# Order of the deferred K and V projections for chunks 1 and 2, interleaved with the start of the attention loop

A Trainium2 kernel in Tile, reviewed for correctness before it was run.

## The reference

~~~python
import jax, jax.numpy as jnp
from jax import lax
import numpy as np
D_MODEL = 1024
BATCH = 1
SEQ = 1024
DEPTH = 2
DEC_BATCH = 8
DEC_SEQ = 1
PAST_LEN = 1024
PAGE_SIZE = 128
N_META = 16
N_A = DEPTH // 2
N_B = DEPTH - N_A
POOL_WINDOWS = (2, 4, 8, 16)
N_POOL_GROUPS = len(POOL_WINDOWS)
POOL_GC = D_MODEL // N_POOL_GROUPS
MAX_POOL = max(POOL_WINDOWS)
POOL_STATE = MAX_POOL - 1
HEAD_DIM = 64
N_HEADS = D_MODEL // HEAD_DIM
N_KV_HEADS = 4
GROUP = N_HEADS // N_KV_HEADS
KV_DIM = N_KV_HEADS * HEAD_DIM
WINDOW = 128
BLOCK = 128
ATTN_SCALE = HEAD_DIM ** -0.5
D_FF = 2816
CONV_W = 3
ALPHA = (2.0 * DEPTH) ** 0.25
BETA = (8.0 * DEPTH) ** -0.25
LN_EPS = 1e-5
NEG = -1e30
kernel_name = "yoco_pool_swa_sink_convffn_step"
def layer_norm(x, g, b):
    xf = x.astype(jnp.float32)
    mu = jnp.mean(xf, axis=-1, keepdims=True)
    var = jnp.mean(jnp.square(xf - mu), axis=-1, keepdims=True)
    y = (xf - mu) * lax.rsqrt(var + LN_EPS) * g.astype(jnp.float32) + b.astype(jnp.float32)
    return y.astype(x.dtype)
def pool_mixer(xs, w_pool, scale):
    L = xs.shape[1]
    xf = xs.astype(jnp.float32)
    cs = jnp.pad(jnp.cumsum(xf, axis=1), ((0, 0), (MAX_POOL, 0), (0, 0)))
    t = jnp.arange(L)
    parts = []
    for gi, w in enumerate(POOL_WINDOWS):
        ch = slice(gi * POOL_GC, (gi + 1) * POOL_GC)
        win = cs[:, MAX_POOL:MAX_POOL + L, ch] - cs[:, MAX_POOL - w:MAX_POOL - w + L, ch]
        cnt = jnp.minimum(w, t + 1).astype(jnp.float32)[None, :, None]
        parts.append(win / cnt - xf[..., ch])
    d = jnp.stack(parts, axis=2).astype(xs.dtype)
    y = jnp.einsum('blgc,gce->blge', d, w_pool).reshape(xs.shape)
    return y * scale
def conv_ffn(xs, prefix, w_in, conv_w, conv_b, w_out):
    S = xs.shape[1]
    gu = xs @ w_in
    g, u = gu[..., :D_FF], gu[..., D_FF:]
    gp = jnp.concatenate([prefix.astype(g.dtype), g], axis=1)
    c = conv_b
    for k in range(CONV_W):
        c = c + gp[:, k:k + S] * conv_w[k]
    h = jax.nn.silu(c) * u
    return h @ w_out, gp[:, -(CONV_W - 1):]
def sink_attention(q, k, v, mask, sinks):
    s = jnp.einsum('...qkgd,...skd->...kgqs', q, k).astype(jnp.float32) * ATTN_SCALE
    s = jnp.where(mask, s, NEG)
    sink = sinks.astype(jnp.float32).reshape(N_KV_HEADS, GROUP, 1, 1)
    m = jnp.maximum(jnp.max(s, axis=-1, keepdims=True), sink)
    e = jnp.exp(s - m)
    den = jnp.sum(e, axis=-1, keepdims=True) + jnp.exp(sink - m)
    p = (e / den).astype(v.dtype)
    return jnp.einsum('...kgqs,...skd->...qkgd', p, v)
def band_blocks(t, pad):
    B = t.shape[0]
    t = jnp.pad(t, ((0, 0), (pad, 0), (0, 0), (0, 0)))
    nb = t.shape[1] // BLOCK
    t = t.reshape(B, nb, BLOCK, N_KV_HEADS, HEAD_DIM)
    prev = jnp.pad(t[:, :-1], ((0, 0), (1, 0), (0, 0), (0, 0), (0, 0)))
    return jnp.concatenate([prev, t], axis=2)
def band_mask(nb, pad):
    n = jnp.arange(nb)[:, None, None]
    i = jnp.arange(BLOCK)[None, :, None]
    j = jnp.arange(2 * BLOCK)[None, None, :]
    qp = n * BLOCK + i
    kp = (n - 1) * BLOCK + j
    return (kp <= qp) & (qp - kp < WINDOW) & (kp >= pad)
def swa_prompt(x, k_band, v_band, mask, pad, w_q, b_q, sinks, w_o, b_o):
    B, L, _ = x.shape
    q = (x @ w_q + b_q).reshape(B, L, N_KV_HEADS, GROUP, HEAD_DIM)
    q = jnp.pad(q, ((0, 0), (pad, 0), (0, 0), (0, 0), (0, 0)))
    Lp = L + pad
    q = q.reshape(B, Lp // BLOCK, BLOCK, N_KV_HEADS, GROUP, HEAD_DIM)
    o = sink_attention(q, k_band, v_band, mask[None, :, None, None], sinks)
    o = o.reshape(B, Lp, N_HEADS * HEAD_DIM)[:, pad:]
    return o @ w_o + b_o
def swa_sample(x, k_all, v_all, mask, w_q, b_q, sinks, w_o, b_o):
    DB, S, _ = x.shape
    q = (x @ w_q + b_q).reshape(DB, S, N_KV_HEADS, GROUP, HEAD_DIM)
    o = sink_attention(q, k_all, v_all, mask[None, None, None], sinks)
    return o.reshape(DB, S, N_HEADS * HEAD_DIM) @ w_o + b_o
def setup_inputs(seed: int = 0) -> dict:
    key = jax.random.key(seed)
    ks = jax.random.split(key, 26)
    nrm = jax.random.normal
    f32 = jnp.float32
    kv_col_scale = jnp.concatenate([jnp.ones((KV_DIM,), f32), jnp.full((KV_DIM,), BETA, f32)])
    return {
        "x_prompt": nrm(ks[0], (BATCH, SEQ, D_MODEL), f32),
        "x_sample": nrm(ks[1], (DEC_BATCH, DEC_SEQ, D_MODEL), f32),
        "state_pool": nrm(ks[2], (N_A, DEC_BATCH, POOL_STATE, D_MODEL), f32),
        "state_conv": nrm(ks[3], (DEPTH, DEC_BATCH, CONV_W - 1, D_FF), f32),
        "state_k_win": nrm(ks[4], (DEC_BATCH, WINDOW, N_KV_HEADS, HEAD_DIM), f32),
        "state_v_win": nrm(ks[5], (DEC_BATCH, WINDOW, N_KV_HEADS, HEAD_DIM), f32),
        "meta_tokens": nrm(ks[6], (N_META, D_MODEL), f32),
        "pool_w": nrm(ks[7], (N_A, N_POOL_GROUPS, POOL_GC, POOL_GC), f32) * (POOL_GC ** -0.5) * BETA,
        "pool_scale": 1.0 + 0.1 * nrm(ks[8], (N_A, D_MODEL), f32),
        "w_kv": nrm(ks[9], (D_MODEL, 2 * KV_DIM), f32) * (D_MODEL ** -0.5) * kv_col_scale,
        "b_kv": 0.02 * nrm(ks[10], (2 * KV_DIM,), f32),
        "attn_w_q": nrm(ks[11], (N_B, D_MODEL, N_HEADS * HEAD_DIM), f32) * (D_MODEL ** -0.5),
        "attn_b_q": 0.02 * nrm(ks[12], (N_B, N_HEADS * HEAD_DIM), f32),
        "attn_sinks": 0.5 * nrm(ks[13], (N_B, N_HEADS), f32),
        "attn_w_o": nrm(ks[14], (N_B, N_HEADS * HEAD_DIM, D_MODEL), f32) * ((N_HEADS * HEAD_DIM) ** -0.5) * BETA,
        "attn_b_o": 0.02 * nrm(ks[15], (N_B, D_MODEL), f32),
        "ffn_w_in": nrm(ks[16], (DEPTH, D_MODEL, 2 * D_FF), f32) * (D_MODEL ** -0.5),
        "ffn_conv_w": nrm(ks[17], (DEPTH, CONV_W, D_FF), f32) * (CONV_W ** -0.5),
        "ffn_conv_b": 0.02 * nrm(ks[18], (DEPTH, D_FF), f32),
        "ffn_w_out": nrm(ks[19], (DEPTH, D_FF, D_MODEL), f32) * (D_FF ** -0.5) * BETA,
        "ln_mix_g": 1.0 + 0.05 * nrm(ks[20], (DEPTH, D_MODEL), f32),
        "ln_mix_b": 0.02 * nrm(ks[21], (DEPTH, D_MODEL), f32),
        "ln_ffn_g": 1.0 + 0.05 * nrm(ks[22], (DEPTH, D_MODEL), f32),
        "ln_ffn_b": 0.02 * nrm(ks[23], (DEPTH, D_MODEL), f32),
    }
def reference(x_prompt, x_sample, state_pool, state_conv, state_k_win, state_v_win,
              meta_tokens, pool_w, pool_scale, w_kv, b_kv,
              attn_w_q, attn_b_q, attn_sinks, attn_w_o, attn_b_o,
              ffn_w_in, ffn_conv_w, ffn_conv_b, ffn_w_out,
              ln_mix_g, ln_mix_b, ln_ffn_g, ln_ffn_b):
    B = x_prompt.shape[0]
    S = x_sample.shape[1]
    meta = jnp.broadcast_to(meta_tokens[None].astype(x_prompt.dtype), (B, N_META, D_MODEL))
    hp = jnp.concatenate([meta, x_prompt], axis=1)
    hs = x_sample
    L = hp.shape[1]
    pad = (-N_META) % BLOCK
    nb = (L + pad) // BLOCK
    new_pool_p, new_pool_s, new_conv_p, new_conv_s = [], [], [], []
    for layer in range(DEPTH):
        if layer < N_A:
            a = layer
            mix_p = pool_mixer(hp, pool_w[a], pool_scale[a])
            ps = jnp.concatenate([state_pool[a].astype(hs.dtype), hs], axis=1)
            mix_s = pool_mixer(ps, pool_w[a], pool_scale[a])[:, -S:]
            new_pool_p.append(hp[:, -POOL_STATE:])
            new_pool_s.append(ps[:, -POOL_STATE:])
        else:
            bi = layer - N_A
            mix_p = swa_prompt(hp, k_band, v_band, mask_p, pad, attn_w_q[bi], attn_b_q[bi],
                               attn_sinks[bi], attn_w_o[bi], attn_b_o[bi])
            mix_s = swa_sample(hs, k_all, v_all, mask_s, attn_w_q[bi], attn_b_q[bi],
                               attn_sinks[bi], attn_w_o[bi], attn_b_o[bi])
        hp = layer_norm(ALPHA * hp + mix_p, ln_mix_g[layer], ln_mix_b[layer])
        hs = layer_norm(ALPHA * hs + mix_s, ln_mix_g[layer], ln_mix_b[layer])
        zero_prefix = jnp.zeros((B, CONV_W - 1, D_FF), hp.dtype)
        f_p, c_p = conv_ffn(hp, zero_prefix, ffn_w_in[layer], ffn_conv_w[layer], ffn_conv_b[layer], ffn_w_out[layer])
        f_s, c_s = conv_ffn(hs, state_conv[layer], ffn_w_in[layer], ffn_conv_w[layer], ffn_conv_b[layer], ffn_w_out[layer])
        new_conv_p.append(c_p)
        new_conv_s.append(c_s)
        hp = layer_norm(ALPHA * hp + f_p, ln_ffn_g[layer], ln_ffn_b[layer])
        hs = layer_norm(ALPHA * hs + f_s, ln_ffn_g[layer], ln_ffn_b[layer])
        if layer == N_A - 1:
            kv_p = (hp @ w_kv + b_kv).reshape(B, L, 2, N_KV_HEADS, HEAD_DIM)
            k_p, v_p = kv_p[:, :, 0], kv_p[:, :, 1]
            new_k_p = k_p[:, -WINDOW:]
            new_v_p = v_p[:, -WINDOW:]
            k_band = band_blocks(k_p, pad)
            v_band = band_blocks(v_p, pad)
            mask_p = band_mask(nb, pad)
            kv_s = (hs @ w_kv + b_kv).reshape(hs.shape[0], S, 2, N_KV_HEADS, HEAD_DIM)
            k_all = jnp.concatenate([state_k_win.astype(hs.dtype), kv_s[:, :, 0]], axis=1)
            v_all = jnp.concatenate([state_v_win.astype(hs.dtype), kv_s[:, :, 1]], axis=1)
            new_k_s = k_all[:, -WINDOW:]
            new_v_s = v_all[:, -WINDOW:]
            qpos = jnp.arange(S)[:, None]
            kpos = (jnp.arange(WINDOW + S) - WINDOW)[None, :]
            mask_s = (kpos <= qpos) & (qpos - kpos < WINDOW)
    y_prompt = hp[:, N_META:]
    y_sample = hs
    return (y_prompt, y_sample,
            jnp.stack(new_pool_p), jnp.stack(new_pool_s),
            jnp.stack(new_conv_p), jnp.stack(new_conv_s),
            new_k_p, new_v_p, new_k_s, new_v_s)
_drawn_inputs = setup_inputs
def setup_inputs(seed=0):
    import zlib
    import numpy as np
    out = dict(_drawn_inputs(seed))
    spreads = {}
    factors = {'meta_tokens': 4.21,
     'attn_b_q': 64.0,
     'attn_sinks': 41.341,
     'attn_b_o': 3.982,
     'ffn_conv_b': 8.0}
    for name, (base, spread) in spreads.items():
        noise = np.random.default_rng([zlib.crc32(name.encode()), seed]).standard_normal(out[name].shape)
        drawn = base * np.exp(spread * noise) if base else spread * noise
        out[name] = __import__('jax').numpy.asarray(drawn.astype(out[name].dtype))
    for name, factor in factors.items():
        out[name] = (out[name] * factor).astype(out[name].dtype)
    return out
~~~

## The kernel before

This version passed the check below.

Parts that the change does not touch are left out, as marked.

~~~python
from contextlib import ExitStack, nullcontext
import concourse.bass as bass
import concourse.tile as tile
from concourse import mybir
from concourse._compat import with_exitstack
F32 = mybir.dt.float32
F32R = mybir.dt.float32r
AF = mybir.ActivationFunctionType
ALU = mybir.AluOpType
AX = mybir.AxisListType
P = 128
D = 1024
KT = D // P
SEQ = 1024
NMETA = 16
NS = 8
DFF = 2816
NF = DFF // P
ALPHA = 2.0 ** 0.5
EPS = 1e-5
NEG = -1e30
WINDOWS = (2, 4, 8, 16)
HALO = 16
CH = (2, 3, 3)
NCH = len(CH)
BLK0 = [sum(CH[:i]) for i in range(NCH)]
WP = [n * P for n in CH]
LEAD = [NMETA + NS] + [0] * (NCH - 1)
WX = [WP[i] + LEAD[i] for i in range(NCH)]
MOFF = NMETA - 2
NV = NS + 2
C_PSC = 0
C_LN = C_PSC + 8
C_CV = C_LN + 64
C_BQ = C_CV + 2 * 4 * NF
C_BK = C_BQ + 8
C_BO = C_BK + 2
NCOL = C_BO + 8
C_XS = 0
C_IC = C_XS + 8 * NS
C_SP = C_IC + 4 * NMETA
# ... lines 42 to 45 left out
def trunk_kernel(ctx: ExitStack, tc: tile.TileContext, ins: dict, outs: dict):
    nc = tc.nc
    pool = ctx.enter_context(tc.tile_pool(name="sb", bufs=1))
    psum = ctx.enter_context(tc.tile_pool(name="ps", bufs=1, space=bass.MemoryType.PSUM))
    def bank(name, tag="mm"):
        return psum.tile([P, 512], F32, tag=tag, bufs=6 if tag == "mm" else 2, name=name)
    def tmp(shape, name, dt=F32):
        return pool.tile(shape, dt, tag="tmp", bufs=8, name=name)
    def ltmp(shape, name, dt=F32):
        return pool.tile(shape, dt, tag="lt", bufs=5, name=name)
    def tiny(shape, name):
        return pool.tile(shape, F32, tag="tiny", bufs=6, name=name)
    def hslot(shape, name, dt=F32R):
        return pool.tile(shape, dt, tag="h", bufs=12, name=name)
    cols = pool.tile([P, NCOL], F32, name="cols")
    ident = pool.tile([P, P], F32, name="ident")
    mask = pool.tile([P, 2, 256], F32, name="mask")
    nsink = pool.tile([P, 16], F32, name="nsink")
    sinkv = pool.tile([P, 2], F32, name="sinkv")
    ones = pool.tile([P, P], F32R, name="ones")
    epsc = pool.tile([P, 1], F32, name="epsc")
    cr = pool.tile([P, NF, NCH, 2], F32, name="carry")
    gs = pool.tile([P, NF, NS], F32, name="gs")
    pre = pool.tile([P, NF, NS], F32, name="pre")
    kb0 = pool.tile([P, 2, NMETA + NS], F32, name="kb0")
    q32 = pool.tile([P, 8, NV], F32, name="q32")
    def xh_tile(c, m, name, dt=F32R):
        return pool.tile([P, WX[c]], dt, tag=f"xh{c}_{m}", name=f"{name}{c}_{m}")
    xh = [[xh_tile(c, m, "xh") for m in range(KT)] for c in range(NCH)]
    xl = [pool.tile([P, KT, WX[c]], F32R, name=f"xl{c}") for c in range(NCH)]
    def col(i):
        return cols[:, i:i + 1]
    def load_w(src, name, tag="w", pieces=1, w=None):
        raw = pool.tile([P, 1024], F32, tag="raw", bufs=2, name=f"raw_{name}")
        nc.sync.dma_start(raw, src)
        if w is None:
            w = pool.tile([P, 2, 1024], F32R, tag=tag, bufs={"w": 4, "wo": 2}.get(tag, 1), name=f"w_{name}")
# ... lines 83 to 99 left out
    def colsum(parts, W, name, on_pe, own=False, split=False, pairs=False, step=KT):
        ps = bank(f"ps_{name}", "ln")[:, :W]
        if on_pe:
# ... lines 103 to 110 left out
            return ps
        s = [None, None]
        for m in range(0, KT, 2):
            i = m // 2 % 2
            a, b = parts(m), parts(m + 1)
            eng = nc.vector if split and i else nc.gpsimd
            if s[i] is None:
                s[i] = a if own else ltmp([P, W], f"s{i}_{name}")
                eng.tensor_tensor(s[i], a, b, ALU.add)
# ... lines 120 to 122 left out
            if (m + 2) % step == 0 and m + 2 < KT:
                yield
        s, s1 = s
        nc.gpsimd.tensor_tensor(s, s, s1, ALU.add)
# ... lines 127 to 136 left out
    def layer_norm(*args, **kw):
        for _ in ln_steps(*args, **kw):
            pass
    def ln_steps(z, W, lni, c, xo, name, out=None, on_pe=False, on_pool=(), lnexp=False, split=False, fin=False):
        again = isinstance(z, list)
        if not again:
            zt, z = z, [z[:, m, :] for m in range(KT)]
        mu = yield from colsum(lambda m: z[m], W, "mu" + name, on_pe, split=split, pairs=fin)
        yield
        def sq(m):
            zm = z[m]
# ... lines 148 to 152 left out
            return t
        var = yield from colsum(sq, W, "var" + name, on_pe, own=True, split=split, step=2 if again else KT)
        yield
        rstd = ltmp([P, W], f"rstd_{name}")
        if lnexp:
            nc.scalar.activation(rstd, var, AF.Ln, bias=epsc)
            nc.scalar.activation(rstd, rstd, AF.Exp, scale=-0.5)
        else:
            nc.scalar.activation(rstd, var, AF.Sqrt, bias=epsc)
            nc.vector.reciprocal(rstd, rstd)
        yield
        for m in range(KT):
            g, b = col(C_LN + 16 * lni + m), col(C_LN + 16 * lni + 8 + m)
            zm = z[m]
            y = ltmp([P, W], f"y_{name}_{m}") if again else zm
            if m in on_pool:
# ... lines 169 to 174 left out
                else:
                    nc.scalar.activation(zm, zm, AF.Identity, bias=b, scale=g)
                if out is None:
                    h, l = xh[c][m][:, xo:xo + W], xl[c][:, m, xo:xo + W]
                    nc.scalar.copy(h, zm)
                    nc.gpsimd.tensor_tensor(l, zm, r32(h), ALU.subtract)
            else:
                nc.vector.scalar_tensor_tensor(y, zm, g, rstd, ALU.mult, ALU.mult)
                zm = y
                if again:
                    xh[c][m] = xh_tile(c, m, "xa")
                if out is not None:
                    nc.scalar.activation(zm, zm, AF.Identity, bias=b)
                else:
# ... lines 189 to 191 left out
            if m % 2 == 1:
                if out is not None:
                    nc.sync.dma_start(out[:, m - 1:m + 1, :], zt[:, m - 1:m + 1, :])
                yield
    def acc_tile(c, W, name):
        return pool.tile([P, KT, W], F32, tag=f"acc{c}", name=name)
    def pool_raw(c, g):
        Wr = HALO + WP[c]
        r0 = NMETA + BLK0[c] * P
        raw = pool.tile([P, 2, Wr], F32, tag="wo" if g == 3 else "raw", bufs=2, name=f"praw{c}_{g}")
# ... lines 202 to 204 left out
    raw0 = pool.tile([P, KT, W0], F32, tag="acc1", name="raw0")
# ... lines 206 to 224 left out
    def pool_chunk(c):
        W = WX[c]
# ... lines 227 to 245 left out
        def rest(g):
# ... lines 247 to 255 left out
            if c == 0:
# ... lines 257 to 262 left out
                nc.vector.scalar_tensor_tensor(dt[:, :, NMETA:NMETA + NS], dsm[:, ks], 1.0 / w, xst[:, ks], ALU.mult, ALU.subtract)
            yield
            nc.scalar.mul(z[:, ks, LEAD[c]:], raw[:, :, p0:], ALPHA)
            if c == 0:
# ... lines 267 to 275 left out
        for g in range(4):
            with tc.issue_after(last[g - 1]) if c == 0 and g else nullcontext():
                if g < 3:
                    sums(g)
                r = rest(g)
                next(r)
            next(r, 0)
        return z
    def cvc(L, j, f):
        return C_CV + (L * 4 + j) * NF + f
    def ffn_pre(L):
        st = pool.tile([P, NF, 2, NS], F32, tag="tmp", bufs=8, name=f"st{L}")
# ... lines 288 to 294 left out
    def ffn(L, first_w):
        gx0 = [0 if L == 0 or c else MOFF for c in range(NCH)]
        ux0 = [0 if L == 0 or c else NMETA for c in range(NCH)]
        lead = [WX[c] - ux0[c] - WP[c] for c in range(NCH)]
        UW = [WX[c] - ux0[c] for c in range(NCH)]
        wg, wu = first_w
# ... lines 301 to 343 left out
        def ffn2(gi, c):
            fs = (2 * gi, 2 * gi + 1)
            W = UW[c]
# ... lines 347 to 376 left out
        def ffn_ln(c):
            o0 = 0 if c == 0 else NS + BLK0[c] * P
            fin = L == 1 and c == NCH - 1
            return ln_steps(acc[c], UW[c], 2 * L + 1, c, ux0[c], f"f{L}{c}", out=outs["yT"][:, :, o0:o0 + UW[c]] if L == 1 else None,
                            on_pe=fin, on_pool=(6, 7), lnexp=c >= NCH - 2, split=True, fin=fin)
        def load_wo(f, tag="wo"):
            wos[f] = load_w(ins["wout"][L, f], f"wo{L}_{f}", tag)
        def load_in(f, tag="w"):
            return load_w(ins["win"][L, f], f"g{L}_{f}", tag), load_w(ins["win"][L, NF + f], f"u{L}_{f}", tag)
        win = {0: first_w, 1: load_in(1), 2: load_in(2, "wo")}
        for c in range(NCH):
            for f in range(3):
                ffn1(f, c, *win[f])
# ... lines 390 to 393 left out
        for f in range(3, NF - 2):
            win[f + 1] = load_in(f + 1)
            for c in range(NCH):
                ffn1(f, c, *win[f])
            if f == 3 or f % 2 == 0:
                for c in range(NCH):
                    ffn2(gi, c)
                gi += 1
# ... lines 402 to 404 left out
        lns = []
        for c in range(NCH):
            ffn1(NF - 2, c, *win[NF - 2])
            if c == 0:
                for cc in range(NCH):
                    ffn2(gi, cc)
                load_wo(NF - 2)
                load_wo(NF - 1)
            ffn1(NF - 1, c, *win[NF - 1])
            if c == NCH - 1:
                exp_tables()
                for _ in lns[0]:
# ... lines 417 to 419 left out
            lns = lns + [ffn_ln(c)]
            if c == NCH - 2:
                for _ in range(2):
                    next(lns[-1])
            else:
                if L == 1 and c == NCH - 1:
                    next(lns[1])
                    next(lns[1])
                    with tc.issue_after(marks[-1]):
                        for _ in lns[0]:
# ... lines 430 to 432 left out
                lns = []
        nc.sync.dma_start(outs["ncp"][L], cr[:, :, NCH - 1, :])
        nc.sync.dma_start(outs["ncs"][L], gs)
    first = None
    exp_tables()
    for c in range(NCH):
        z = pool_chunk(c)
        layer_norm(z, WX[c], 0, c, 0, f"m0{c}", on_pe=(c < 2), on_pool=(6, 7), lnexp=True)
# ... lines 441 to 445 left out
    nc.sync.dma_start(sinkv[:80], ins["sinkv"])
    nc.gpsimd.tensor_scalar(nsink, nsink, -1.0, None, ALU.mult)
    ffn(0, first)
    nc.sync.dma_start(outs["npp"], ins["xtail"])
# ... lines 450 to 454 left out
    KS = [pool.tile([P, 2, 9 * P], F32R, tag="wo", bufs=2, name=f"KS{c}") for c in range(2)]
    V0 = pool.tile([P, 1 + CH[0], 2, 256], F32R, tag="acc0", name="V0")
    V1 = pool.tile([P, 8 - CH[0], 2, 256], F32R, tag="acc2", name="V1")
# ... lines 458 to 464 left out
        nc.gpsimd.memset(r32(KS[i][:, :, :P]), 0.0)
    nc.gpsimd.memset(r32(V0[:, 0]), 0.0)
    def proj_k(c, i):
        ps = bank(f"pk{c}_{i}")[:, :WX[c]]
        mm3(ps, wparts(wk[i]), xparts(c, 0, WX[c]))
        b = col(C_BK + i)
        if c == 0:
            n0 = LEAD[0]
            nc.scalar.activation(kb0[:, i, :n0], ps[:, :n0], AF.Identity, bias=b)
        d0 = P + BLK0[c] * P
        segs = [(LEAD[c], WX[c], d0)] + ([(0, LEAD[0], 0)] if c == 0 else [])
        for a, e, o in segs:
            for hf in range(2):
                rs, os_ = slice(64 * hf, 64 * hf + 64), slice(64 - 64 * hf, 128 - 64 * hf)
                hi = KS[i][rs, hf, o:o + e - a]
                nc.scalar.activation(hi, ps[rs, a:e], AF.Identity, bias=b[rs])
                nc.vector.scalar_tensor_tensor(KS[i][os_, hf, o:o + e - a], ps[rs, a:e], b[rs], r32(hi), ALU.add, ALU.subtract)
        if c == NCH - 1:
            kt = tmp([P, P], f"kout{i}")
            nc.scalar.activation(kt, ps[:, WX[c] - P:], AF.Identity, bias=b)
            nc.sync.dma_start(outs["kp"][:, i, :], kt)
    vb0 = ltmp([P, 256], "vb0")
    def proj_v(c):
        blks = ([(0, 0, LEAD[0])] if c == 0 else []) + [(1 + BLK0[c] + j, LEAD[c] + j * P, P) for j in range(CH[c])]
        for bi, x0, M in blks:
            ps = bank(f"pv{bi}")
            n = 0
            for k in range(KT):
                w = wv[k // 4]
                ws = slice((k % 4) * 256, (k % 4 + 1) * 256)
                for xx, s in ((xh[c][k], 0), (xl[c][:, k], 0), (xh[c][k], 1)):
                    nc.tensor.matmul(ps[:M, :256], lhsT=xx[:, x0:x0 + M], rhs=w[:, s, ws], start=(n == 0), stop=(n == 3 * KT - 1))
                    n += 1
            v = vb0 if bi == 0 else tmp([P, 256], f"v{bi}")
            vt = vblk(bi)
            nc.vector.tensor_tensor(v[:M], ps[:M, :256], bvb[:M], ALU.add)
            nc.scalar.copy(vt[:M, 0, :], v[:M])
            nc.vector.tensor_tensor(vt[:M, 1, :], v[:M], r32(vt[:M, 0, :]), ALU.subtract)
            if bi == 8:
                nc.sync.dma_start(outs["vp"], v)
            yield
    O = {}
    class Q:
        def __init__(self, c, t, w):
            self.c, self.t, self.x0 = c, t, (MOFF if c == 0 else 0)
            self.W, self.n, self.done = WX[c] - self.x0, WP[c], 0
            self.ps = bank(f"pq{c}_{t}")[:, :self.W]
            self.q1 = hslot([P, 2, self.n], f"q1_{c}_{t}")
            self.q2 = hslot([P, 2, self.n], f"q2_{c}_{t}")
            self.w = w
        def slice(self, upto):
            mv = xparts(self.c, self.x0, WX[self.c])
            wt = wparts(self.w)
            for n in range(self.done, upto):
                k, i = divmod(n, 3)
                nc.tensor.matmul(self.ps, lhsT=wt[k][i // 2], rhs=mv[k][i % 2], start=(n == 0), stop=(n == 3 * KT - 1))
            self.done = upto
            if upto == 3 * KT:
                self.finish()
        def finish(self):
            ps, t = self.ps, self.t
            b = col(C_BQ + t)
            if self.c == 0:
                nc.scalar.activation(q32[:, t, :], ps[:, :NV], AF.Identity, bias=b)
            pq = ps[:, self.W - self.n:]
            for i in range(2):
                rs, os_ = slice(64 * i, 64 * i + 64), slice(64 - 64 * i, 128 - 64 * i)
                hi = self.q1[rs, i, :]
                nc.scalar.activation(hi, pq[rs], AF.Identity, bias=b[rs])
                nc.sync.dma_start(r32(self.q2[os_, i, :]), r32(hi))
            for i in range(2):
                rs, os_ = slice(64 * i, 64 * i + 64), slice(64 - 64 * i, 128 - 64 * i)
                hi, lo = self.q1[rs, i, :], self.q2[rs, i, :]
                nc.vector.scalar_tensor_tensor(lo, pq[rs], b[rs], r32(hi), ALU.add, ALU.subtract)
                nc.sync.dma_start(r32(self.q1[os_, i, :]), r32(lo))
    def att_s(u, q):
        c, t, j = u
        ps = bank(f"s{c}_{t}_{j}")
        e = tmp([P, 2, 257], f"e{c}_{t}_{j}")
        mx = tiny([P, 2, 2], f"mx{c}_{t}_{j}")
        kb = BLK0[c] + j
        for i in range(2):
            o = ps[:, 256 * i:256 * i + 256]
            kk = KS[t // 4][:, i, kb * P:kb * P + 256]
            nc.tensor.matmul(o, lhsT=q.q1[:, i, j * P:(j + 1) * P], rhs=kk, start=True, stop=False)
            nc.tensor.matmul(o, lhsT=q.q2[:, i, j * P:(j + 1) * P], rhs=kk, start=False, stop=True)
        ns = nsink[:, 2 * t:2 * t + 2]
        nc.gpsimd.tensor_copy(e[:, :, 256], ns)
        for i in range(2):
            nc.vector.tensor_tensor_reduce(e[:, i, :256], ps[:, 256 * i:256 * i + 256], mask[:, 0 if kb == 0 else 1, :], -0.125,
                                           ns[:, i:i + 1], ALU.add, ALU.min, mx[:, 0, i:i + 1])
            nc.scalar.activation(e[:, i, :], e[:, i, :], AF.Exp, bias=mx[:, 0, i:i + 1], scale=-1.0, accum_out=mx[:, 1, i:i + 1])
        nc.vector.reciprocal(mx[:, 1, :], mx[:, 1, :])
        for i in range(2):
            nc.vector.tensor_scalar(e[:, i, :256], e[:, i, :256], mx[:, 1, i:i + 1], None, ALU.mult)
        return e
    def att_t(u, e):
        c, t, j = u
        tp = bank(f"tp{c}_{t}_{j}")
        for k in range(2):
            for i in range(2):
                nc.tensor.transpose(out=tp[:, k * 256 + i * P:k * 256 + (i + 1) * P], in_=e[:, i, k * P:(k + 1) * P], identity=ident)
        ph, pl = (ring[:, k, :] for k in next(slots))
        nc.scalar.copy(ph, tp)
        nc.vector.tensor_tensor(pl, tp, r32(ph), ALU.subtract)
        return ph, pl
    def att_v(u, ph, pl):
        c, t, j = u
        kb = BLK0[c] + j
        vs = slice((t // 4) * P, (t // 4 + 1) * P)
        if j == 0:
            O[c, t] = hslot([P, 2, WP[c] + (NV if c == 0 else 0)], f"o{c}_{t}")
        o = O[c, t]
        av = bank(f"av{c}_{t}_{j}")[:, :256]
        n = 0
        for k in range(2):
            V = vblk(kb + k)
            for s, p_ in ((0, ph), (0, pl), (1, ph)):
                nc.tensor.matmul(av, lhsT=V[:, s, vs], rhs=p_[:, k * 256:(k + 1) * 256], start=(n == 0), stop=(n == 5))
                n += 1
        a = (NV if c == 0 else 0) + j * P
        parts = [(slice(64 * i, 64 * i + 64), av[64 * i:64 * i + 64, i * P:(i + 1) * P]) for i in range(2)]
        for rs, src in parts:
            nc.scalar.copy(o[rs, 0, a:a + P], src)
        for rs, src in parts:
            nc.vector.tensor_tensor(o[rs, 1, a:a + P], src, r32(o[rs, 0, a:a + P]), ALU.subtract)
    def load_state(i):
        kv = pool.tile([P, 2, NS, P], F32, tag="w", bufs=4, name=f"kv{i}")
        nc.sync.dma_start(kv[:, 0], ins["kst"][i])
        nc.sync.dma_start(kv[:, 1], ins["vst"][i])
        nc.gpsimd.tensor_copy(kv[:, 0, :, 0], kb0[:, i, NMETA:NMETA + NS])
        nc.sync.dma_start(kv[0:1, 1, :, :], vb0[NMETA:NMETA + NS, i * P:(i + 1) * P])
        return kv
    def att_virtual(i, kv):
        NR = NV * 8
        kst, vst = kv[:, 0], kv[:, 1]
        qb = tmp([P, NV, 8], f"qb{i}")
        nc.gpsimd.memset(qb, 0.0)
        for hf in range(2):
            rs = slice(64 * hf, 64 * hf + 64)
            nc.vector.tensor_copy(qb[rs, :, 4 * hf:4 * hf + 4], q32[rs, 4 * i:4 * i + 4, :].rearrange("p g v -> p v g"))
        yield
        ps = bank(f"vs{i}")
        vmask = tmp([P, P], f"vmask{i}")
        nc.sync.dma_start(vmask[:NR], ins["vmask"])
        nc.tensor.matmul(ps[:NMETA, :16], lhsT=kb0[:, i, :NMETA], rhs=qb[:, :2, :], start=True, stop=True)
        for v in range(2, NV):
            nc.tensor.matmul(ps[:, v * 8:v * 8 + 8], lhsT=kst[:, v - 2, :], rhs=qb[:, v, :], start=True, stop=True)
        st = tmp([P, NR], f"vst{i}")
        nc.gpsimd.memset(st[:, :16], 0.0)
        nc.vector.tensor_copy(st[:NMETA, :16], ps[:NMETA, :16])
        nc.vector.tensor_copy(st[:, 16:], ps[:, 16:NR])
        yield
        tp = bank(f"vt{i}")
        nc.tensor.transpose(out=tp[:NR, :P], in_=st, identity=ident)
        e = tmp([P, P], f"ve{i}")
        mx = tiny([P, 4], f"vm{i}")
        sk = sinkv[:NR, i:i + 1]
        nc.vector.tensor_tensor_reduce(e[:NR], tp[:NR, :P], vmask[:NR], 0.125, sk, ALU.add, ALU.max, mx[:NR, 0:1])
        nc.gpsimd.tensor_scalar(mx[:NR, 1:2], mx[:NR, 0:1], -1.0, None, ALU.mult)
        nc.scalar.activation(e[:NR], e[:NR], AF.Exp, bias=mx[:NR, 1:2], accum_out=mx[:NR, 2:3])
        nc.scalar.activation(mx[:NR, 3:4], sk, AF.Exp, bias=mx[:NR, 1:2])
        nc.gpsimd.tensor_tensor(mx[:NR, 2:3], mx[:NR, 2:3], mx[:NR, 3:4], ALU.add)
        nc.vector.reciprocal(mx[:NR, 2:3], mx[:NR, 2:3])
        nc.vector.tensor_scalar(e[:NR], e[:NR], mx[:NR, 2:3], None, ALU.mult)
        yield
        tp2 = bank(f"vt2{i}")
        nc.tensor.transpose(out=tp2[:, :NR], in_=e[:NR], identity=ident[:NR, :NR])
        pt = tmp([P, NR], f"vp{i}")
        nc.vector.tensor_copy(pt, tp2[:, :NR])
        yield
        av = bank(f"vav{i}")
        nc.tensor.matmul(av[:, :16], lhsT=vb0[:NMETA, i * P:(i + 1) * P], rhs=pt[:NMETA, :16], start=True, stop=True)
        for v in range(2, NV):
            nc.tensor.matmul(av[:, v * 8:v * 8 + 8], lhsT=vst[:, v - 2, :], rhs=pt[:, v * 8:v * 8 + 8], start=True, stop=True)
        avr = av[:, :NR].rearrange("p (v g) -> p v g", g=8)
        for g in range(4):
            for hf in range(2):
                rs = slice(64 * hf, 64 * hf + 64)
                o = O[0, 4 * i + g]
                nc.scalar.copy(o[rs, 0, :NV], avr[rs, :, 4 * hf + g])
                nc.vector.tensor_tensor(o[rs, 1, :NV], avr[rs, :, 4 * hf + g], r32(o[rs, 0, :NV]), ALU.subtract)
    def o_weights(c, half, mp):
        return load_w(ins["wo"][half, mp], f"wo_{c}_{half}_{mp}", pieces=2)
    def o_piece(c, half, m, w, z):
        x0 = MOFF if c == 0 else 0
        W = WX[c] - x0
        ps = bank(f"pz{c}_{half}_{m}", "ln")[:, :W]
        o = (m % 2) * 512
        wts = [(w[:, 0, o + k * P:o + (k + 1) * P], w[:, 1, o + k * P:o + (k + 1) * P]) for k in range(4)]
        mm3(ps, wts, [(O[c, 4 * half + t][:, 0, :], O[c, 4 * half + t][:, 1, :]) for t in range(4)])
        if half == 0:
            y = tmp([P, W], f"zx{c}_{m}")
            nc.scalar.activation(y, r32(xh[c][m][:, x0:]), AF.Identity, bias=col(C_BO + m), scale=ALPHA)
            nc.vector.scalar_tensor_tensor(y, r32(xl[c][:, m, x0:]), ALPHA, y, ALU.mult, ALU.add)
            z.append(xh_tile(c, m, "z", F32)[:, :W])
            nc.vector.tensor_tensor(z[m], y, ps, ALU.add)
        else:
            nc.vector.tensor_tensor(z[m], z[m], ps, ALU.add)
    def later_kv():
        vals = (None for c in range(1, NCH) for _ in proj_v(c))
        next(vals)
        yield
        for i in range(2):
            proj_k(2, i)
            yield
        for _ in vals:
            yield
    for i in range(2):
        proj_k(0, i)
    for _ in proj_v(0):
        pass
    for i in range(2):
        proj_k(1, i)
    heads = [(c, t) for c in range(NCH) for t in range(8)]
    ring = pool.tile([P, 6, 512], F32R, tag="acc1", name="ring")
    slots = iter([(k, k + 1) for _ in range(64) for k in (4, 0, 2)])
    early = ring[:, :4, :].rearrange("p (a b) c -> p a (b c)", a=2)
    wq = {0: load_w(ins["wq"][0], "wq0", pieces=2, w=early)}
    qs = {heads[0]: Q(0, 0, wq[0])}
    qs[heads[0]].slice(24)
    fill = later_kv()
    next(fill)
    nc.sync.dma_start(outs["knew"], kb0[:, :, NMETA:NMETA + NS])
    nc.sync.dma_start(outs["vnew"], vb0[NMETA:NMETA + NS, :])
    exp_tables()
    LAG_T, LAG_V = 3, 5
    units = [(c, t, j) for c, t in heads for j in range(CH[c])]
    es, pts, side, jobs = {}, {}, [], []
    for c in range(NCH):
        base = units.index((c, 0, 0))
        for half, at in ((0, base + 6 * CH[c] + 3), (1, base + 8 * CH[c] + LAG_V)):
            jobs += [(at + m, c, half, m) for m in range(KT)]
    wo, za, lns = {}, {}, []
    def want_wo(i):
        if i < len(jobs) and jobs[i][1:] not in wo:
            _, c, half, m = jobs[i]
            w = o_weights(c, half, m // 2)
            wo[c, half, m], wo[c, half, m + 1] = w, w
    def run_job(i):
        _, c, half, m = jobs[i]
        if (half, m) == (0, 0):
            za[c] = []
        o_piece(c, half, m, wo[c, half, m], za[c])
        if (half, m) == (1, KT - 1):
            lns.append(ln_steps(za[c], WX[c] - (MOFF if c == 0 else 0), 2, c, MOFF if c == 0 else 0, f"m1{c}", lnexp=True, on_pool=(1, 3, 5, 7)))
    ji = 0
    for n in range(len(units) + LAG_V + 1):
        if n < len(units):
            c, t, j = units[n]
            h = heads.index((c, t))
            if h + 1 < len(heads):
                nc_, nt_ = heads[h + 1]
                if j == 0:
                    wq[h + 1] = load_w(ins["wq"][nt_], f"wq{h + 1}", pieces=2, w=early if h == 0 else None)
                    qs[nc_, nt_] = Q(nc_, nt_, wq[h + 1])
                if c == 0 and j == 0 and t in (3, 5):
                    kv = load_state(t // 4)
                qs[nc_, nt_].slice(24 * (j + 1) // CH[c])
            if c == 0 and j == 0 and t in (3, 7):
                side.append((n, att_virtual(t // 4, kv)))
            es[n] = att_s(units[n], qs[c, t])
        if 0 <= n - LAG_T < len(units):
            pts[n - LAG_T] = att_t(units[n - LAG_T], es.pop(n - LAG_T))
        if 0 <= n - LAG_V < len(units):
            att_v(units[n - LAG_V], *pts.pop(n - LAG_V))
        next(fill, 0)
        if n % 3 == 0:
            for g in lns:
                next(g, 0)
        for n0, g in list(side):
            if (n - n0 < 3 or n - n0 >= LAG_V + 1) and next(g, 0) == 0:
                side.remove((n0, g))
        if ji < len(jobs) and n >= jobs[ji][0] - 3:
            want_wo(ji)
        if ji < len(jobs) and n >= jobs[ji][0]:
            want_wo(ji + 1)
            want_wo(ji + 2)
            run_job(ji)
            ji += 1
    first = None
    while ji < len(jobs):
        want_wo(ji)
        want_wo(ji + 2)
        if ji == len(jobs) - 4:
            first = (load_w(ins["win"][1, 0], "g1_0"), load_w(ins["win"][1, NF], "u1_0"))
        run_job(ji)
        ji += 1
    for g in lns:
        for _ in g:
            pass
    ffn_pre(1)
    ffn(1, first)
_OUTS = {
    "yT": (P, KT, NS + SEQ), "npp": (15, D), "nps": (NS, 15 * D), "ncp": (2, P, NF, 2), "ncs": (2, P, NF, NS),
    "nco": (2 * NS, DFF), "kold": (NS, 127 * 256), "vold": (NS, 127 * 256), "kp": (P, 2, P), "vp": (P, 256),
    "knew": (P, 2, NS), "vnew": (NS, 256),
}
def _lay_out(inputs):
    import numpy as np
    a = {k: np.asarray(v) for k, v in inputs.items()}
    f = np.float32
    o = {}
    def fm(x):
        return x.T.reshape(-1, P, x.shape[0]).transpose(1, 0, 2)
    xp, xs, meta = a["x_prompt"][0], a["x_sample"][:, 0], a["meta_tokens"]
    o["xq"] = fm(np.concatenate([np.zeros((HALO, D), f), meta, xp], 0))
    sp = a["state_pool"][0]
    spf = sp.reshape(NS, 15, KT, P).transpose(3, 2, 0, 1)
    o["sp"] = spf[:, 4:]
    o["spn"] = sp.reshape(NS, 15 * D)
    o["xsn"] = xs
    o["xtail"] = xp[-15:]
    o["sc"] = a["state_conv"].reshape(2, NS, 2, NF, P).transpose(0, 4, 3, 2, 1)
    o["sco"] = a["state_conv"][:, :, 1].reshape(2 * NS, DFF)
    o["kst"] = a["state_k_win"].transpose(2, 3, 0, 1).reshape(2, P, NS, P)
    o["vst"] = a["state_v_win"].reshape(NS, P, 2, P).transpose(2, 1, 0, 3)
    o["kn"] = a["state_k_win"].reshape(NS, P * 256)
    o["vn"] = a["state_v_win"].reshape(NS, P * 256)
    o["pw"] = a["pool_w"][0].reshape(4, 2, P, 256).transpose(2, 0, 1, 3).reshape(P, 2048)
    wkv = a["w_kv"]
    o["wk"] = wkv[:, :256].reshape(KT, P, 2, P).transpose(2, 1, 0, 3).reshape(2, P, 1024)
    o["wv"] = wkv[:, 256:].reshape(KT, P, 256).transpose(1, 0, 2).reshape(P, 2048)
    wq = a["attn_w_q"][0].reshape(KT, P, 2, 2, 4, 64)
    o["wq"] = wq.transpose(2, 4, 1, 0, 3, 5).reshape(8, P, 1024)
    wo = a["attn_w_o"][0].reshape(2, 2, 4, 64, KT, P)
    wo = wo.transpose(0, 4, 1, 3, 2, 5).reshape(2, 4, 2, P, 4, P)
    o["wo"] = wo.transpose(0, 1, 3, 2, 4, 5).reshape(2, 4, P, 1024)
    o["win"] = a["ffn_w_in"].reshape(2, KT, P, 2 * NF, P).transpose(0, 3, 2, 1, 4).reshape(2, 2 * NF, P, 1024)
    o["wout"] = a["ffn_w_out"].reshape(2, NF, P, 1024)
    bq = a["attn_b_q"][0].reshape(2, 2, 4, 64).transpose(1, 3, 0, 2).reshape(P, 8)
    def pc(v):
        return v.reshape(-1, P).T
    parts = [pc(a["pool_scale"][0])]
    for L in range(2):
        parts += [pc(a["ln_mix_g"][L]), pc(a["ln_mix_b"][L]), pc(a["ln_ffn_g"][L]), pc(a["ln_ffn_b"][L])]
    for L in range(2):
        parts += [pc(a["ffn_conv_w"][L, j]) for j in range(3)] + [pc(a["ffn_conv_b"][L])]
    parts += [bq, pc(a["b_kv"][:256]), pc(a["attn_b_o"][0])]
    o["cols"] = np.concatenate(parts, 1)
    o["bv"] = np.broadcast_to(a["b_kv"][256:], (P, 256))
    sk = a["attn_sinks"][0].reshape(2, 2, 4)
    o["sinkb"] = np.broadcast_to(sk.transpose(0, 2, 1).reshape(16), (P, 16))
    o["sinkv"] = np.broadcast_to(sk.reshape(2, 8).T[None], (NV, 8, 2)).reshape(NV * 8, 2)
    i, j = np.arange(P)[:, None], np.arange(P)[None, :]
    cur = j <= i
    first = (j < NMETA) & (j - NMETA > i - P)
    m = np.stack([np.concatenate([first, cur], 1), np.concatenate([j > i, cur], 1)], 1)
    o["mask"] = np.where(m, f(0), f(NEG))
    vm = np.ones((NV, 8, P), bool)
    vm[0] = np.arange(P) < NMETA - 1
    vm[1] = np.arange(P) < NMETA
    o["vmask"] = np.where(vm.reshape(NV * 8, P), f(0), f(NEG))
    t = np.arange(NMETA) + 1
    invc = np.broadcast_to(np.stack([f(1) / np.minimum(w, t).astype(f) for w in WINDOWS]).reshape(1, -1), (P, 4 * NMETA))
    o["cols0"] = np.concatenate([fm(xs).reshape(P, -1), invc, spf[:, :4, :, 12:].reshape(P, -1)], 1)
    o["ident"] = np.eye(P, dtype=f)
    return {k: np.ascontiguousarray(v) for k, v in o.items()}
def kernel(**inputs):
    import numpy as np
    import concourse.bacc as _bacc
    from concourse.bass_utils import run_bass_kernel_spmd as _run
    nc = _bacc.Bacc("TRN2", target_bir_lowering=False, num_devices=1, dynamic_dma_scratch_size=1024)
    arrays = _lay_out(inputs)
    ins = {k: nc.dram_tensor(f"in_{k}", v.shape, F32, kind="ExternalInput").ap() for k, v in arrays.items()}
    outs = {k: nc.dram_tensor(f"out_{k}", s, F32, kind="ExternalOutput").ap() for k, s in _OUTS.items()}
    with tile.TileContext(nc, schedule_with_timeline_sim=True) as tc:
        trunk_kernel(tc, ins, outs)
    res = _run(nc, [{f"in_{k}": v for k, v in arrays.items()}], core_ids=[0]).results[0]
    r = {k: res[f"out_{k}"] for k in _OUTS}
    y = r["yT"].transpose(2, 1, 0).reshape(NS + SEQ, D)
    ncp = r["ncp"].transpose(0, 3, 2, 1).reshape(2, 1, 2, DFF)
    ncn = r["ncs"].transpose(0, 3, 2, 1).reshape(2, NS, 1, DFF)
    nco = r["nco"].reshape(2, NS, 1, DFF)
    kp = r["kp"].transpose(2, 1, 0).reshape(1, P, 4, 64)
    vp = r["vp"].reshape(1, P, 4, 64)
    knew = r["knew"].transpose(2, 1, 0).reshape(NS, 1, 4, 64)
    vnew = r["vnew"].reshape(NS, 1, 4, 64)
    return (
        np.ascontiguousarray(y[NS:].reshape(1, SEQ, D)), np.ascontiguousarray(y[:NS].reshape(NS, 1, D)),
        r["npp"].reshape(1, 1, 15, D), r["nps"].reshape(1, NS, 15, D),
        np.ascontiguousarray(ncp), np.concatenate([nco, ncn], 2),
        np.ascontiguousarray(kp), vp,
        np.concatenate([r["kold"].reshape(NS, 127, 4, 64), knew], 1),
        np.concatenate([r["vold"].reshape(NS, 127, 4, 64), vnew], 1),
    )
~~~

## The change

The generator `later_kv` feeds the remaining K/V projection work into the attention loop, one piece per trip. The change makes it follow chunk order: all three V blocks of chunk 1, then both K halves of chunk 2, then the three V blocks of chunk 2. This drops the shared `vals` generator and the special first `next(vals)`. It still yields eight times, and every K and V block is still ready long before the attention units that read it.

~~~diff
--- before.py
+++ after.py
@@ -661,15 +661,14 @@
             nc.vector.tensor_tensor(z[m], y, ps, ALU.add)
         else:
             nc.vector.tensor_tensor(z[m], z[m], ps, ALU.add)
     def later_kv():
-        vals = (None for c in range(1, NCH) for _ in proj_v(c))
-        next(vals)
-        yield
+        for _ in proj_v(1):
+            yield
         for i in range(2):
             proj_k(2, i)
             yield
-        for _ in vals:
+        for _ in proj_v(2):
             yield
     for i in range(2):
         proj_k(0, i)
     for _ in proj_v(0):
~~~

## The check

The check is the build for the chip, then a run in the instruction-level simulator with its race detector on. The run must end, and the outputs must be finite and agree with the reference within bounds. The ways it can end:

A. it passes
B. a data race: two accesses to the same memory (SBUF, PSUM or DRAM) that nothing orders, a PSUM bank conflict among them
C. a semaphore race: a wait that different increments can meet, or an increment or clear that is not ordered with a wait and can change what the wait sees
D. deadlock or hang: instructions wait on each other for ever, whether the build finds the cycle, the simulator stops, or the run times out
E. NaN or inf turns up in an output or on the way
F. wrong values: finite, but they differ from the reference by more than the check allows
G. a read of memory that was never written or still holds another tile's data, or an access out of bounds
H. the build refuses the kernel: no space, an operand or instruction that the hardware rules do not allow, or a check of the builder such as low-precision accumulation
I. the chip stops the program with an error

## The review, before the run

**Consumers of K and V (safe).** With `CH = (2, 3, 3)` and `BLK0 = [0, 2, 5]`, chunk 1 units are n = 16..39 and chunk 2 units are n = 40..63. `att_s` first needs chunk 2's K columns at n = 40; they are now written at n = 2 and 3. `att_v` first needs V block 3 for unit 15 or 16, around n = 20. Blocks 3 to 8 are all written by n = 6. The values do not change, only their order.

**Yield count (safe).** Both versions have eight pieces: 1+2+5 before, 3+2+3 now. One runs at `next(fill)` before the loop, the rest at n = 0..6.

**New piece schedule.**
- Pre-loop: v3.
- n = 0: v4. n = 1: v5.
- n = 2: `proj_k(2, 0)`. n = 3: `proj_k(2, 1)`.
- n = 4, 5, 6: v6, v7, v8.

The old schedule was v3 pre-loop, `proj_k(2, 0)` at n = 0, `proj_k(2, 1)` at n = 1, then v4 to v8. The last use of `wk[0]` therefore moves from n = 0 to the end of n = 2, and that of `wk[1]` from n = 1 to n = 3.

**Weight slots (least trusted place).** `load_w` gives tag "w" four slots. `wk[0]`, `wk[1]`, `wv[0]` and `wv[1]` are four tiles of `[P, 2, 1024]`. Their loads are in omitted lines, but no other place fits them:
- `KS0` and `KS1` hold both "wo" slots.
- `V0`, `ring` and `V1` hold acc0, acc1 and acc2.
- "h", "tmp", "lt" and "raw" slots are too small.
- The visible tags already add up to almost the 224 KiB that the Trainium skill's SBUF page gives per partition, so another 8 KiB tag is unlikely.

The code agrees: `wq0` and `wq1` are placed in `early`, a slice of `ring`, because no "w" slot is free yet.

At n = 2, head h = 1 and j = 0, so `load_w(ins["wq"][nt_], f"wq{h + 1}", pieces=2, w=early if h == 0 else None)` asks for a "w" slot for wq2. Before the change, both `wk` tiles had had their last reader by then. Now the state is:
- `wk[0]` is still needed by `proj_k(2, 0)`, traced at the end of this same trip by `next(fill, 0)`.
- `wk[1]` is needed at n = 3.
- `wv[0]` and `wv[1]` are needed up to v8 at n = 6.

All four slots have readers later in the code.

**Can the scheduler move `proj_k(2, 0)` ahead?** Its PSUM tile is `bank(f"pk{c}_{i}")`, tag "mm". Tiles of one tag get their first writes in code order. Earlier in trip n = 2, `Q(0, 2)` makes `pq0_2`, also "mm", and `qs[nc_, nt_].slice(24 * (j + 1) // CH[c])` issues its first twelve matmuls. The cycle is:
1. `pq0_2`'s first matmul needs wq2.
2. wq2 needs a "w" slot, and the earliest to free is `wk[0]`.
3. `wk[0]` is released only after `proj_k(2, 0)`'s matmuls.
4. Those write `pk2_0`, which cannot take an "mm" bank before `pq0_2` does.

Free banks do not help, because the order blocks it. Waiting for `wv` instead fails in the same way: pv6 to pv8 come later still in the "mm" order. The build's scheduler runs out of ready work.

**Other checks (safe).**
- xh/xl reuse: chunk 1's `z` tiles are first written from n = 37, long after the projections read `xh[1]`.
- `ring`/`early`: unchanged; `att_t` starts at n = 3 with slots 4 and 5.
- Races and semaphores: Tile still generates every wait, and no manual synchronisation was added.
- Numerics, shapes, dtypes and matmul start/stop flags are untouched.

Chances: A 7%, B 1%, C 0%, D 88%, E 0%, F 1%, G 1%, H 2%, I 0%.

Forecast: D

## The result

The version deadlocked.

~~~text
DeadlockException: Deadlock detected!
Tile w_wq2_8101 (needed by I-8102, InstTensorCopy from kernel.py::86) is waiting for a slot of tag 'w' of pool 'sb' (bufs=4); all of that tag's slots are held by w_wk0_7660, w_wk1_7665, w_wv0_7670, w_wv1_7675.
Tile raw_wq4_8400 (needed by I-8401, InstDMACopy from kernel.py::80) is waiting for a slot of tag 'raw' of pool 'sb' (bufs=2); all of that tag's slots are held by raw_wq2_8099, raw_wq3_8243.
If the tiles on a line above must be live at the same time, raise bufs= for their tag or give some of them another tag.
  line 830, in kernel: with tile.TileContext(nc, schedule_with_timeline_sim=True) as tc:
~~~

## The repair

A later version passed the same check. Against the failing version:

~~~diff
--- before.py
+++ after.py
@@ -657,19 +657,20 @@
             y = tmp([P, W], f"zx{c}_{m}")
             nc.scalar.activation(y, r32(xh[c][m][:, x0:]), AF.Identity, bias=col(C_BO + m), scale=ALPHA)
             nc.vector.scalar_tensor_tensor(y, r32(xl[c][:, m, x0:]), ALPHA, y, ALU.mult, ALU.add)
             z.append(xh_tile(c, m, "z", F32)[:, :W])
             nc.vector.tensor_tensor(z[m], y, ps, ALU.add)
         else:
             nc.vector.tensor_tensor(z[m], z[m], ps, ALU.add)
     def later_kv():
         for _ in proj_v(1):
-            yield
+            pass
+        yield
         for i in range(2):
             proj_k(2, i)
             yield
         for _ in proj_v(2):
             yield
     for i in range(2):
         proj_k(0, i)
     for _ in proj_v(0):
         pass
~~~

## Why

**Where waiter and holders stand in code order.** `proj_v` yields after each block, so the failing `later_kv` gives v3 at `next(fill)` before the loop, v4 at n = 0, v5 at n = 1, `proj_k(2, 0)` at n = 2, `proj_k(2, 1)` at n = 3, and v6 to v8 at n = 4 to 6. `CH[0]` is 2, so n = 2 is unit (0, 1, 0), with h = 1 and j = 0. At the top of that trip, `load_w(ins["wq"][nt_], f"wq{h + 1}", pieces=2, w=early if h == 0 else None)` asks for wq2 in tag "w". Only at the bottom does `next(fill, 0)` trace `proj_k(2, 0)`, the last reader of `wk[0]`. The waiter therefore stands first and every holder's last reader stands later.

**Who waits for whom.** The message lists the holders of the four "w" slots: `w_wk0_7660, w_wk1_7665, w_wv0_7670, w_wv1_7675`.
- `wk[0]` is read until the end of n = 2.
- `wk[1]` is read until n = 3.
- Both `wv` tiles are read until v8 at n = 6.

The copy into `w_wq2_8101` needs one of these slots.

**Why the holder cannot go first.** `proj_k(2, 0)` writes `bank(f"pk{c}_{i}")`, tag "mm". In the same trip, `Q(0, 2)` made `pq0_2` earlier, in the same tag. First writes in one tag keep code order, so `pk2_0` waits for `pq0_2`. The first matmul into `pq0_2` reads wq2, which waits for `wk[0]`, which waits for the matmuls into `pk2_0`. The banks for v6 to v8 come later still, so the `wv` slots offer no way out.

**The second line of the message is a consequence.** Tag "raw" has two slots. `raw_wq2_8099` is held because its copy into wq2 cannot run. `raw_wq3_8243` is held because wq3 stands behind wq2 in tag "w". The DMA for wq4, requested at n = 6, then finds no slot. Raising `bufs` on "raw" would not break the cycle.

**Why the earlier version passed.** It traced v3 before the loop, then `proj_k(2, 0)` at n = 0 and `proj_k(2, 1)` at n = 1. Both `wk` tiles had their last readers before wq2 was requested.

**The repair.** Turning the `yield` inside `for _ in proj_v(1):` into `pass` puts v3, v4 and v5 all in the pre-loop `next(fill)`. `proj_k(2, 0)` returns to n = 0, `proj_k(2, 1)` to n = 1, and v6 to v8 fall at n = 2 to 4. wq2 at n = 2 can then take a slot whose last reader stands earlier, and wq3 at n = 4 can take the other `wk` slot. By n = 6, wq2 and both `wv` tiles are finished as well. This removes the cycle rather than silencing the check, and the repaired version passed. The single `yield` added after the loop only sets the pace: without it `proj_k(2, 0)` would also move before the loop, which should free `wk[0]` even sooner (not run). The chunk order brought in by the change survives in the repair, so that order was not the fault. The fault was the trip in which the K projections landed.

**Not settled.** The message prints the "w" and "raw" waits but not the "mm" link, which is inferred from the code and the first-write rule. Line 86 of the kernel is among the lines left out. Whether a fifth "w" slot of 8 KiB would fit in SBUF is not shown (not run).

## On a chip

No program came out of this version: the deadlock was raised at `with tile.TileContext(nc, schedule_with_timeline_sim=True) as tc:`, while the kernel was being built, so nothing reached a chip. If the same circular waits were issued by hand, the kernel would be expected to hang, since the Trainium skill's page "Debugging Trainium Hangs" names an unsatisfiable set of semaphore waits as a cause of hangs; this was not run.

## The review in hindsight

The forecast was right, and the tool named the same waiter, tag and four holders. The deciding step was to recount the generator trip by trip and see that "The last use of `wk[0]` therefore moves from n = 0 to the end of n = 2", the very trip that requests wq2. The second step was just as necessary: asking "Can the scheduler move `proj_k(2, 0)` ahead?" and finding `pq0_2` in front of `pk2_0` in the "mm" order. Without that link, a late reader alone would not prove a deadlock.

That the `wk` and `wv` tiles share tag "w" was inferred by elimination, with the SBUF total stated but not added up; the message confirms the inference. One small slip: V block 3 is first read by unit 16, whose `att_v` runs at n = 21, not "unit 15 or 16, around n = 20". It does not touch the result. The review did not follow the stall on into the "raw" slots, the second line of the message.

## What to carry to other kernels

When work in a generator is reordered or split into more yields, recount in which trip each piece lands and find the last reader of every weight tile it uses. Compare that point with the next request for a slot of the same tag: if all slots still have later readers, look for a second ordered tag, such as a PSUM bank, that keeps those readers behind the waiter. Moving both K projections two trips later was enough here to turn a passing kernel into a build-time deadlock; had either stayed before wq2's request, its `wk` slot would have had no later reader. Where the tool lists several waiting tags, find which stall causes the others before raising any `bufs`.
